# A change to a kernel

A Trainium2 kernel in Tile for eight cores. Each change is traced through the code before it is run; then its result is given, and at the end why.

## The inputs

From the reference program:

~~~python
D_MODEL = 1024
BATCH = 1
SEQ = 512
DEPTH = 2
GRID_W = 64
CTX_LEN = 256
N_MIXERS = 2
N_A_LAYERS = (DEPTH + N_MIXERS - 1) // N_MIXERS
N_B_LAYERS = DEPTH // N_MIXERS
DN_ALPHA = (2.0 * DEPTH) ** 0.25
DN_BETA = (8.0 * DEPTH) ** -0.25
LN_EPS = 1e-5
CHUNK = 128
ROWS_PER_CHUNK = CHUNK // GRID_W
A_WIDTH = D_MODEL
A_HEADS = 8
A_GROUP = A_WIDTH // A_HEADS
GLA_HEADS = 4
GLA_DK = D_MODEL // 2 // GLA_HEADS
GLA_DV = D_MODEL // GLA_HEADS
GLA_QK = GLA_HEADS * GLA_DK
GLA_V = GLA_HEADS * GLA_DV
GLA_GATE_RANK = 16
GLA_TAU = 16.0
GLA_CHUNK = 64
GLA_IN = 2 * GLA_QK + 2 * GLA_V + 2 * GLA_GATE_RANK
PEER_HEADS = 8
PEER_NKEYS = 128
PEER_EXPERTS = PEER_NKEYS * PEER_NKEYS
PEER_QDIM = 128
PEER_HALF = PEER_QDIM // 2
PEER_TOPK = 16
PEER_BLOCK = 128
kernel_name = "hybrid_chunkmlp_gla_peer_prefix_dit"
_drawn_inputs = setup_float32
def setup_float32(seed: int = 0) -> dict:
    key = jax.random.key(0)
    ks = jax.random.split(key, 24)
    f32 = jnp.float32
    def nrm(k, shape, s):
        return jax.random.normal(k, shape, f32) * s
    d = D_MODEL
    return {
        "x": nrm(ks[0], (BATCH, SEQ, d), 1.0),
        "c": nrm(ks[1], (BATCH, d), 1.0),
        "ctx": nrm(ks[2], (BATCH, CTX_LEN, d), 1.0),
        "c_ctx": nrm(ks[3], (d,), 1.0),
        "w_mod": nrm(ks[4], (DEPTH, d, 6 * d), 0.5 * d ** -0.5),
        "b_mod": nrm(ks[5], (DEPTH, 6 * d), 0.01),
        "ln_g": 1.0 + nrm(ks[6], (DEPTH, 2, d), 0.01),
        "ln_b": nrm(ks[7], (DEPTH, 2, d), 0.01),
        "a_w_in": nrm(ks[8], (N_A_LAYERS, d, 2 * A_WIDTH), d ** -0.5),
        "a_norm_g": 1.0 + nrm(ks[9], (N_A_LAYERS, A_WIDTH), 0.01),
        "a_norm_b": nrm(ks[10], (N_A_LAYERS, A_WIDTH), 0.01),
        "a_w_s": nrm(ks[11], (N_A_LAYERS, A_HEADS, CHUNK, CHUNK), CHUNK ** -0.5),
        "a_b_s": 1.0 + nrm(ks[12], (N_A_LAYERS, A_HEADS, CHUNK), 0.01),
        "a_w_out": nrm(ks[13], (N_A_LAYERS, A_WIDTH, d), DN_BETA * A_WIDTH ** -0.5),
        "b_w_in": nrm(ks[14], (N_B_LAYERS, d, GLA_IN), d ** -0.5),
        "b_w_gate": nrm(ks[15], (N_B_LAYERS, 2, GLA_GATE_RANK, GLA_QK), GLA_GATE_RANK ** -0.5),
        "b_gate_bias": nrm(ks[16], (N_B_LAYERS, 2, GLA_QK), 0.01),
        "b_gn_g": 1.0 + nrm(ks[17], (N_B_LAYERS, GLA_V), 0.01),
        "b_w_out": nrm(ks[18], (N_B_LAYERS, GLA_V, d), DN_BETA * GLA_V ** -0.5),
        "p_w_q": nrm(ks[19], (DEPTH, d, PEER_HEADS * PEER_QDIM), d ** -0.5),
        "p_keys": nrm(ks[20], (DEPTH, 2, PEER_NKEYS, PEER_HALF), PEER_HALF ** -0.5),
        "p_u": nrm(ks[21], (DEPTH, PEER_EXPERTS, d), d ** -0.5),
        "p_v": nrm(ks[22], (DEPTH, PEER_EXPERTS, d), DN_BETA),
    }
def setup_float32(seed=0):
    import zlib
    import numpy as np
    out = dict(_drawn_inputs(seed))
    spreads = {}
    factors = {'ctx': 6.189,
     'c_ctx': 8.0,
     'b_mod': 4.544,
     'a_norm_g': 37.309,
     'a_norm_b': 40.541,
     'a_b_s': 42.475,
     'b_w_gate': 3.952,
     'b_gate_bias': 8.0,
     'b_gn_g': 64.0}
    for name, (base, spread) in spreads.items():
        noise = np.random.default_rng([zlib.crc32(name.encode()), seed]).standard_normal(out[name].shape)
        drawn = base * np.exp(spread * noise) if base else spread * noise
        out[name] = __import__('jax').numpy.asarray(drawn.astype(out[name].dtype))
    for name, factor in factors.items():
        out[name] = (out[name] * factor).astype(out[name].dtype)
    return out
def setup_inputs():
    return {k: jnp.asarray(v).astype(jnp.bfloat16) for k, v in setup_float32(0).items()}
~~~

## The kernel

This version passes the check below. Parts that the changes do not touch are left out, as marked.

~~~python
import math
from concourse import mybir, bass
AF = mybir.ActivationFunctionType
OP = mybir.AluOpType
BF = mybir.dt.bfloat16
F32 = mybir.dt.float32
I32 = mybir.dt.int32
U16 = mybir.dt.uint16
GROUPS = [list(range(8))]
ALPHA = 4.0 ** 0.25
EPS = 1e-5
ALL8 = ("core_a", "core_b", "hbm")
NEG = -3.0e38
LAST = ((0, 512), (512, 768), (768, 1024))
def input_shard_spec():
    return {
                "w_mod": (None, None, ALL8),
        "b_mod": (None, ALL8),
        "a_norm_g": (None, ALL8),
        "a_norm_b": (None, ALL8),
        "a_w_s": (None, ALL8, None, None),
        "a_b_s": (None, ALL8, None),
        "b_gn_g": (None, ALL8),
        "p_u": (None, ALL8, None),
        "p_v": (None, ALL8, None),
    }
class K:
    def __init__(self, tc, ins, outs):
        self.tc, self.nc, self.ins, self.out = tc, tc.nc, ins, outs[0]
    def xchg(self, out, in_, stream=None, **kw):
        with self.tc.collective(replica_groups=GROUPS, shared_outs=[out], sems=1, stream=stream) as cc:
            (recv,) = cc.sems
            inc = cc.remote_dma_broadcast_einops(out, in_, remote_sem=recv, **kw)
            cc.wait_inc(recv, inc, acquire=[out])
    def xreduce(self, out, in_, pattern, stream=None):
        with self.tc.collective(replica_groups=GROUPS, shared_outs=[out], shared_ins=[in_], sems=1, stream=stream) as cc:
            (recv,) = cc.sems
            inc = cc.remote_dma_broadcast_einops(out, in_, remote_sem=recv, reduce=pattern, op=OP.add)
            cc.wait_inc(recv, inc, acquire=[out], acquire_for_writing=[in_])
    def bk(self):
        return self.psb.tile([128, 512], F32, name="bk", tag="bk")
    def sm(self, dt=F32):
        return self.pss.tile([128, 512 if dt == F32 else 1024], dt, name="sm", tag="sm")
    def table(self, name):
        self.nc.scalar.preload_act_table_set(name)
    def after(self, dst, src):
        self.nc.gpsimd.tensor_copy(dst, src)
    def consts(self, tp):
        nc, cp = self.nc, self.cp
        ii = tp.tile([128, 128], I32, name="ii")
        nc.gpsimd.iota(ii[:], [[1, 128]], base=0, channel_multiplier=0)
        pi = cp.tile([128, 1], I32, name="pi")
        nc.gpsimd.iota(pi[:], [[0, 1]], base=0, channel_multiplier=1)
        iof = tp.tile([128, 128], F32, name="iof")
        nc.vector.tensor_copy(iof[:], ii[:])
        pf = cp.tile([128, 1], F32, name="pf")
        nc.vector.tensor_copy(pf[:], pi[:])
        self.idf = cp.tile([128, 128], F32, name="idf")
        nc.vector.tensor_scalar(self.idf[:], iof[:], pf[:], None, OP.is_equal)
        self.idb = cp.tile([128, 128], BF, name="idb")
        nc.vector.tensor_copy(self.idb[:], self.idf[:])
        yield
        self.ik = cp.tile([128, 2, 128], I32, name="ik")
        nc.vector.tensor_copy(self.ik[:], ii[:].unsqueeze(1).to_broadcast([128, 2, 128]))
        jc = tp.tile([128, 1], F32, name="jc")
        nc.vector.tensor_scalar(jc[:], pf[:], 64.0, None, OP.is_ge)
        same = tp.tile([128, 128], F32, name="same")
        nc.vector.tensor_scalar(same[:], iof[:], 64.0, jc[:], OP.is_ge, OP.is_equal)
        self.gmask = cp.tile([128, 2, 128], F32, name="gmask")
        nc.vector.tensor_scalar(self.gmask[:, 0, :], iof[:], pf[:], None, OP.is_ge)
        nc.vector.tensor_scalar(self.gmask[:, 1, :], iof[:], pf[:], None, OP.is_le)
        nc.vector.tensor_mul(self.gmask[:], self.gmask[:], same[:].unsqueeze(1).to_broadcast([128, 2, 128]))
        self.csel = cp.tile([128, 2], F32, name="csel")
        nc.vector.tensor_copy(self.csel[:, 1:2], jc[:])
        nc.vector.tensor_scalar(self.csel[:, 0:1], jc[:], -1.0, 1.0, OP.mult, OP.add)
        self.gmex = cp.tile([128, 2, 128], F32, name="gmex")
        nc.vector.tensor_tensor(self.gmex[:], same[:].unsqueeze(1).to_broadcast([128, 2, 128]), self.gmask[:], OP.subtract)
        self.io8 = cp.tile([128, 128, 8], BF, name="io8")
        nc.vector.tensor_copy(self.io8[:], ii[:].unsqueeze(2).to_broadcast([128, 128, 8]))
        self.ones = cp.tile([128, 128], BF, name="ones")
        nc.vector.memset(self.ones[:], 1.0)
        self.inv256 = cp.tile([128, 128], BF, name="inv256")
        nc.vector.memset(self.inv256[:], 1.0 / 256.0)
        self.epst = cp.tile([128, 1], F32, name="epst")
        nc.vector.memset(self.epst[:], EPS)
        par = cp.tile([4, 1], I32, name="par")
        nc.vector.tensor_scalar(par[:], pi[0:4, :], 1, None, OP.bitwise_and)
        self.sel = cp.tile([4, 2], BF, name="sel")
        nc.vector.tensor_copy(self.sel[:, 1:2], par[:])
        nc.vector.tensor_scalar(self.sel[:, 0:1], self.sel[:, 1:2], -1.0, 1.0, OP.mult, OP.add)
    def vector_load(self):
        nc, cp, ins = self.nc, self.cp, self.ins
        rows = cp.tile([28, 128], BF, name="crows")
        nc.sync.dma_start(out=rows[0:8, :], in_=ins["c"][:, :].rearrange("o (k p) -> (o k) p", p=128))
        nc.sync.dma_start(out=rows[8:16, :], in_=ins["c_ctx"][:].rearrange("(k p) -> k p", p=128))
        nc.sync.dma_start(out=rows[16:28, :], in_=ins["b_mod"][:, :].rearrange("l (i p) -> (l i) p", p=128))
        return rows
    def vectors(self, rows):
        nc, cp, ins = self.nc, self.cp, self.ins
        ps = self.sm(BF)
        nc.tensor.transpose(ps[:, 0:28], rows[:], self.idb[0:28, 0:28])
        self.bm = cp.tile([128, 12], F32, name="bm")
        nc.vector.tensor_copy(self.bm[:], ps[:, 16:28])
        sc = cp.tile([128, 8, 2], F32, name="sc")
        nc.scalar.activation(sc[:].rearrange("p k g -> p g k"), ps[:, 0:16].rearrange("p (g k) -> p g k", g=2), AF.Silu)
        self.sc4 = cp.tile([128, 8, 4], BF, name="sc4")
        nc.vector.tensor_copy(self.sc4[:, :, 0:2], sc[:])
        nc.vector.tensor_sub(self.sc4[:, :, 2:4], sc[:], self.sc4[:, :, 0:2])
    def vectors2_load(self):
        nc, cp, ins = self.nc, self.cp, self.ins
        rows = cp.tile([67, 128], BF, name="vrows")
        nc.sync.dma_start(out=rows[64:65, :], in_=ins["a_norm_g"][:, :])
        nc.sync.dma_start(out=rows[65:66, :], in_=ins["a_norm_b"][:, :])
        nc.sync.dma_start(out=rows[66:67, :], in_=ins["b_gn_g"][:, :])
        nc.sync.dma_start(out=rows[0:32, :], in_=ins["ln_g"][:, :, :].rearrange("l j (k p) -> (l j k) p", p=128))
        nc.sync.dma_start(out=rows[32:64, :], in_=ins["ln_b"][:, :, :].rearrange("l j (k p) -> (l j k) p", p=128))
        return rows
    def vectors2(self, rows):
        nc, cp = self.nc, self.cp
        ps = self.sm(BF)
        nc.tensor.transpose(ps[:, 0:67], rows[:], self.idb[0:67, 0:67])
        self.vc = cp.tile([128, 67], F32, name="vc")
        nc.vector.tensor_copy(self.vc[:], ps[:, 0:67])
        self.lng = lambda l, j: self.vc[:, (l * 2 + j) * 8:(l * 2 + j) * 8 + 8]
        self.lnb = lambda l, j: self.vc[:, 32 + (l * 2 + j) * 8:32 + (l * 2 + j) * 8 + 8]
    def mod_load(self, l, gate=None):
        wm = self.modp.tile([128, 8, 768], BF, name="wm", tag="wm", bufs=1)
        for k in range(0, 8, 4):
            if gate is not None:
                self.after(wm[0:1, k, 0:1], gate)
            self.nc.sync.dma_start(out=wm[:, k:k + 4, :], in_=self.ins["w_mod"][l, k * 128:(k + 4) * 128, :].rearrange("(k p) c -> p k c", p=128))
        return wm
    def mod_layer(self, l, wm):
        nc = self.nc
        pm = self.modp.tile([128, 6, 4], F32, name=f"pm{l}")
        for kh in range(2):
            ps = self.sm() if l == 0 else self.bk()
            for i in range(6):
                for k in range(4 * kh, 4 * kh + 4):
                    nc.tensor.matmul(ps[:, 4 * i:4 * i + 4], lhsT=wm[:, k, i * 128:(i + 1) * 128], rhs=self.sc4[:, k, :], start=k % 4 == 0, stop=k % 4 == 3)
            pv = ps[:, 0:24].rearrange("p (i g) -> p i g", g=4)
            if kh == 0:
                nc.vector.tensor_copy(pm[:], pv)
                nc.vector.tensor_add(pm[:, :, 0:2], pm[:, :, 0:2], self.bm[:, 6 * l:6 * l + 6].unsqueeze(2).to_broadcast([128, 6, 2]))
            else:
                nc.vector.tensor_add(pm[:], pm[:], pv)
        mo = self.modp.tile([128, 6, 2], F32, name=f"mo{l}")
        nc.vector.tensor_add(mo[:], pm[:, :, 0:2], pm[:, :, 2:4])
        self.mo = mo
        mr = self.cp.tile([128, 6, 8, 2], F32, name=f"mr{l}")
        self.xchg(mr[:].rearrange("p a k g -> p (a k g)").rearrange("p (r f) -> p r f", r=8), mo[:].rearrange("p i g -> p (i g)"), repeat="R p f -> S p R f")
        return mr
    def mod_row(self, col, spans, t):
        nc = self.nc
        cb = [self.rowp.tile([128, 8, 128], BF, name="cb", tag="cb", bufs=4) for _ in range(2 if t.dtype == F32 else 1)]
        for g, a, b in spans:
            src = col[:, :, g:g + 1].to_broadcast([128, 8, b - a])
            nc.vector.tensor_copy(cb[0][:, :, a:b], src)
            if len(cb) > 1:
                nc.vector.tensor_tensor(cb[1][:, :, a:b], src, cb[0][:, :, a:b], OP.subtract)
        T = spans[-1][2]
        def go():
            for j in range(2):
                ps = self.sm()
                for k in range(4):
                    for i, c in enumerate(cb):
                        nc.tensor.matmul(ps[0:T, k * 128:(k + 1) * 128], lhsT=c[:, j * 4 + k, 0:T], rhs=self.idb[:], start=i == 0, stop=i == len(cb) - 1)
                nc.scalar.copy(t[:, j * 512:(j + 1) * 512], ps[0:T, :])
        return t, go
    def gb(self, l, j, sh, s, name):
        nc = self.nc
        G = self.cp.tile([128, 8, 2], F32, name=name + "G")
        B = self.cp.tile([128, 8, 2], F32, name=name + "B")
        g = self.lng(l, j).unsqueeze(2).to_broadcast([128, 8, 2])
        b = self.lnb(l, j).unsqueeze(2).to_broadcast([128, 8, 2])
        nc.vector.scalar_tensor_tensor(G[:], s, 1.0, g, OP.add, OP.mult)
        nc.vector.scalar_tensor_tensor(B[:], s, 1.0, b, OP.add, OP.mult)
        nc.vector.tensor_add(B[:], B[:], sh)
        return G, B
    def load_ut(self, l, gate=None, extra=None, e0=0, ne=0, egate=None):
        nc = self.nc
        UT = self.tabp.tile([128, 16, 8, 128], BF, name="UT", tag="UT", bufs=1)
        box, ring = {}, []
        self.box = box
        def load(us, et):
            nc.sync.dma_start(out=us, in_=self.ins["p_u"][l, et * 128:(et + 2) * 128, :].rearrange("(a p) d -> p a d", p=128))
        for i, et in enumerate(range(e0, e0 + ne, 2)):
            us = extra[:, 2 * i:2 * i + 2, :]
            self.after(us[0:1, 0, 0:1], egate)
            load(us, et)
            box[et] = us
        def unit(et):
            if et % 2 == 0 and et not in box:
                us = self.tabp.tile([128, 2, 1024], BF, name="ust", tag="ust", bufs=2)
                ring.append(et)
                if gate is not None and len(ring) <= 2:
                    self.after(us[0:1, 0, 0:1], gate)
                load(us[:], et)
                box[et] = us
            ps = self.sm(BF)
            for k in range(8):
                nc.tensor.transpose(ps[:, k * 128:(k + 1) * 128], box[et - et % 2][:, et % 2, k * 128:(k + 1) * 128], self.idb[:])
            nc.scalar.copy(UT[:, et].rearrange("p k e -> p (k e)"), ps[:])
        self.units = [lambda et=et: unit(et) for et in range(16)]
        return UT
    def fill(self, n=16):
        for u in self.units[:n]:
            u()
        self.units = self.units[n:]
    def load_ut2(self):
        self.UT = self.load_ut(1)
    def ut_extra(self, wov):
        for et in (4, 6):
            us = wov[:, 4 + et:6 + et, :]
            self.after(us[32:64, 0, 0:1], self.redl[:, 1023:1024])
            self.nc.sync.dma_start(out=us, in_=self.ins["p_u"][1, et * 128:(et + 2) * 128, :].rearrange("(a p) d -> p a d", p=128))
            self.box[et] = us
    def keys_load(self, l):
        nc = self.nc
        kn = self.cp.tile([128, 2, 64], BF, name=f"kn{l}")
        nc.sync.dma_start(out=kn[:], in_=self.ins["p_keys"][l].rearrange("h k d -> k h d"))
        return kn
    def load_keys(self, l):
# ... lines 224 to 227 left out
        if l == 1:
            kb = self.cp.tile([128, 128], BF, name="kb1")
            nc.vector.tensor_copy(kb[:], ps[:, 0:128])
            return kb
        kb = self.cp.tile([128, 256], BF, name=f"kb{l}")
# ... lines 233 to 236 left out
    def rstd(self, out, var, tp, nm):
        v = self.nc.vector
        shp = list(out.shape)
        a = tp.tile(shp, F32, name=nm + "a")
        t = tp.tile(shp, F32, name=nm + "t")
        z = tp.tile(shp, F32, name=nm + "z")
# ... lines 243 to 252 left out
    def ln_core(self, y, n, r0, r1, sfx="", have=False, act=True):
        nc = self.nc
        T = r1 - r0
        if have:
            st = self.st[r0:r1]
        else:
            st = self.lnp.tile([96, 2, 6], F32, name="st" + sfx)[r0:r1]
            for j in range(2):
                nc.vector.bn_stats(st[:, j, :], y[r0:r1, j * 512:(j + 1) * 512])
        mv = self.lnp.tile([96, 2], F32, name="mv" + sfx)[r0:r1]
        nc.vector.bn_aggr(mv, st.rearrange("p a b -> p (a b)"))
        rs = self.lnp.tile([96, 1], F32, name="rs" + sfx)[r0:r1]
        if act:
            lv = self.lnp.tile([96, 1], F32, name="lv" + sfx)[r0:r1]
            nc.scalar.activation(lv, mv[:, 1:2], AF.Ln, bias=self.epst[r0:r1, :])
            nc.scalar.activation(rs, lv, AF.Exp, scale=-0.5)
        else:
            v = nc.vector
            tt = self.lnp.tile([96, 3], F32, name="nt" + sfx)[r0:r1]
# ... lines 272 to 282 left out
    def load_lr(self, l, j, T):
        nc = self.nc
        lr = self.lnp.tile([96, 2, 1024], BF, name="lr")
        nc.sync.dma_start(out=lr[0:T, 0, :], in_=self.ins["ln_g"][l, j:j + 1, :].partition_broadcast(T))
        nc.sync.dma_start(out=lr[0:T, 1, :], in_=self.ins["ln_b"][l, j:j + 1, :].partition_broadcast(T))
        return lr
    def resid(self, n, lr, T, eng):
        nc = self.nc
        eng.tensor_mul(n[0:T, :], n[0:T, :], lr[0:T, 0, :])
        eng.tensor_add(n[0:T, :], n[0:T, :], lr[0:T, 1, :])
        return n
    def to_hT(self, n, r0, r1, G, B, hi, lo, h32):
        nc = self.nc
        T = r1 - r0
# ... lines 297 to 300 left out
        parts = [(0, 0, 64), (1, 64, 96)] if r0 == 0 and r1 == 96 else [(0, 0, 64)] if r0 == 0 else [(1, 0, 32)]
        pa = pp[1][:, 0:5 * T].rearrange("p (k t) -> p k t", t=T)
        tm = self.cp.tile([128, 5, 64], F32, name="tm")
        def scaled(dst):
            for k in range(3):
                for g, a, b in parts:
                    nc.scalar.activation(dst[:, k, a:b], o(k)[:, a:b], AF.Identity, bias=B[:, k, g:g + 1], scale=G[:, k, g:g + 1])
            for g, a, b in parts:
                bc = lambda x: x[:, 3:8, g:g + 1].to_broadcast([128, 5, b - a])
                nc.vector.tensor_tensor(tm[:, :, 0:b - a], pa[:, :, a:b], bc(G), OP.mult)
                nc.vector.tensor_tensor(dst[:, 3:8, a:b], tm[:, :, 0:b - a], bc(B), OP.add)
        scaled(hi)
# ... lines 313 to 316 left out
    def chunk_mlp(self, pool, rows, con):
        nc, ins = self.nc, self.ins
        vr = self.vectors2_load()
        ws = pool.tile([128, 128], BF, name="ws")
        nc.sync.dma_start(out=ws[:], in_=ins["a_w_s"][0, 0, :, :])
        xn = pool.tile([128, 6, 1024], BF, name="xn")
        nc.sync.dma_start(out=xn[:, 0:4], in_=ins["x"][0].rearrange("(t p) d -> p t d", p=128))
        wiv = pool.tile([128, 8, 128], BF, name="wiv")
        wiu = pool.tile([128, 8, 128], BF, name="wiu")
        wi_src = lambda c: ins["a_w_in"][0, :, bass.ds(self.pid * 128 + c, 128)].rearrange("(k p) c -> p k c", p=128)
        nc.sync.dma_start(out=wiv[:], in_=wi_src(1024))
        self.vectors(rows)
# ... lines 329 to 332 left out
        wsT = pool.tile([128, 128], BF, name="wsT")
# ... lines 334 to 336 left out
        cst = pool.tile([128, 128], F32, name="cst")
# ... lines 338 to 344 left out
        bsb = pool.tile([128, 128], BF, name="bsb")
        self.after(bsb[0:1, 0:1], mo)
        nc.sync.dma_start(out=bsb[:], in_=ins["a_b_s"][0, 0:1, :].partition_broadcast(128))
        xo = self.modp.tile([96, 1024], BF, name="xo")
        nc.sync.dma_start(out=xo[0:64, :], in_=ins["x"][0, bass.ds(self.pid * 64, 64), :])
        nc.sync.dma_start(out=xo[64:96, :], in_=ins["ctx"][0, bass.ds(self.pid * 32, 32), :])
        self.kn = [self.keys_load(l) for l in range(2)]
        wov = self.tabp.tile([128, 16, 1024], BF, name="V", tag="V", bufs=1)
# ... lines 353 to 355 left out
        xT = self.cp.tile([128, 8, 768], BF, name="he", tag="he", bufs=1)
        def xt(t):
            ps = self.sm(BF)
            for k in range(8):
                nc.tensor.transpose(ps[:, k * 128:(k + 1) * 128], xn[:, t, k * 128:(k + 1) * 128], self.idb[:])
            eng = nc.scalar.copy if t % 2 else nc.vector.tensor_copy
            eng(xT[:, :, t * 128:(t + 1) * 128], ps[:].rearrange("p (k t) -> p k t", t=128))
# ... lines 363 to 365 left out
        s1 = pool.tile([128, 8, 2], F32, name="s1p")
        nc.vector.tensor_scalar(s1[:], s, 1.0, None, OP.add)
        wsp = self.tabp.tile([128, 4, 8, 256], BF, name="wq", tag="wq", bufs=1)
# ... lines 369 to 372 left out
        def w32(c0, g, act):
            w = pool.tile([128, 8, 128], F32, name="w32", tag="w32", bufs=3)
            if act:
                for k in range(8):
                    nc.scalar.mul(w[:, k, :], w_in[c0][:, k, :], s1[:, k, g:g + 1])
            else:
                nc.gpsimd.tensor_mul(w[:], w_in[c0][:], bcs(g))
            return w
        def hi(c0, g, n=1):
            for k in range(0, 8, 8 // n):
                ks = slice(k, k + 8 // n)
                nc.vector.tensor_mul(whi[g][:, ks, c0:c0 + 128], w_in[c0][:, ks, :], bcs(g)[:, ks, :])
        def lo(c0, g, w, eng):
            eng.tensor_sub(wlo[g][:, :, c0:c0 + 128], w[:], whi[g][:, :, c0:c0 + 128])
        hi(128, 0, 2)
        wv = [w32(128, 0, False), w32(128, 1, True)]
        shs = pool.tile([128, 8, 4], BF, name="shs")
# ... lines 390 to 393 left out
        vg = pool.tile([128, 6, 128], F32, name="vg")
        stt = pool.tile([128, 6, 6], F32, name="stt")
        pv = {}
        def vmm(t, w):
            g = 0 if t < 4 else 1
            if w is whi:
                pv[t] = self.bk() if t < 4 else self.sm()
            for k in range(8):
                nc.tensor.matmul(pv[t][:, 0:128], lhsT=xT[:, k, t * 128:(t + 1) * 128], rhs=w[g][:, k, 128:256], start=w is whi and k == 0, stop=False)
# ... lines 403 to 408 left out
        bv = pool.tile([4, 2, 128], BF, name="bv")
# ... lines 410 to 433 left out
        str_ = pool.tile([128, 8, 36], F32, name="str")
        self.usr = pool.tile([128, 8, 192], BF, name="usr")
        self.xchg(str_[:], stt[:].rearrange("p a b -> p (a b)"), repeat="R p f -> S p R f")
        self.UT = self.load_ut(0, self.usr[0:1, 0, 0:1], wov[:, 8:16], 0, 8, str_[0:1, 0, 0:1])
        psc = self.sm()
        for k in range(8):
            nc.tensor.matmul(psc[:, 0:4], lhsT=wiu[:, k, :], rhs=shs[:, k, :], start=k == 0, stop=k == 7)
        bu = pool.tile([128, 4], F32, name="bu")
        nc.vector.tensor_copy(bu[:], psc[:, 0:4])
        bus = pool.tile([128, 2], F32, name="bus")
        nc.vector.tensor_add(bus[:], bu[:, 0:2], bu[:, 2:4])
        nc.vector.tensor_add(cst[:], cst[:], bsb[:])
        ug = pool.tile([128, 768], F32, name="ug")
        for g, (a, b) in enumerate(((0, 512), (512, 768))):
            ps = self.sm()
            for k in range(8):
# ... lines 450 to 453 left out
        self.g1[0], go = self.mod_row(mr[:, 2], ((0, 0, 64), (1, 64, 96)), self.modp.tile([96, 1024], F32, name="g1_0"))
        rows = [self.mod_row(mr[:, 5], ((g, 0, 128),), self.cp.tile([128, 1024], BF, name=f"g2_0{g}")) for g in range(2)]
        self.g2[0] = [r[0] for r in rows]
        self.GB2 = [self.gb(0, 0, mr[:, 3], mr[:, 4], "m02"), None]
        mv = pool.tile([128, 6, 2], F32, name="mv6")
        for t in range(6):
            nc.vector.bn_aggr(mv[:, t, :], str_[:, :, t * 6:(t + 1) * 6])
        rs = pool.tile([128, 6], F32, name="rs6")
        self.rstd(rs[:], mv[:, :, 1], pool, "r6")
        vn = pool.tile([128, 6, 128], F32, name="vn", tag="w32", bufs=3)
        vhi = pool.tile([128, 6, 128], BF, name="vhi")
        vlo = pool.tile([128, 6, 128], BF, name="vlo")
# ... lines 466 to 474 left out
        us = pool.tile([128, 768], F32, name="us", tag="w32", bufs=3)
# ... lines 476 to 486 left out
        uss = pool.tile([128, 8, 2, 96], BF, name="uss")
# ... lines 488 to 491 left out
        usr = self.usr
        self.xchg(usr[:], uss[:].rearrange("p s h t -> p s (h t)"), rearrange="R p S f -> S p R f")
        self.wq_load(0, usr[0:1, 0, 0:1])
        self.wm1 = self.mod_load(1, usr[0:1, 0, 0:1])
# ... lines 496 to 507 left out
    def ysum(self, pss, g1, x, T):
        nc = self.nc
        y = self.lnp.tile([96, 1024], F32, name="y")
        self.st = self.lnp.tile([96, 4, 6], F32, name="st")
        for j in range(4):
            cs = slice(j * 256, j * 256 + 256)
            nc.vector.tensor_mul(y[0:T, cs], pss[j][0:T, 0:256], g1[:, cs])
            nc.vector.scalar_tensor_tensor(y[0:T, cs], x[0:T, cs], ALPHA, y[0:T, cs], OP.mult, OP.add)
            nc.vector.bn_stats(self.st[0:T, j, :], y[0:T, cs])
        return y
    def mods1(self, mr):
        self.GB1 = self.gb(0, 1, mr[:, 0], mr[:, 1], "m11")
        self.GB2[1] = self.gb(1, 0, mr[:, 3], mr[:, 4], "m12")
    def rows1(self):
        mr = self.mr1
        self.g1[1], go1 = self.mod_row(mr[:, 2], ((0, 0, 64),), self.cp.tile([64, 1024], BF, name="g1_1"))
        t, go2 = self.mod_row(mr[:, 5], ((0, 0, 128),), self.cp.tile([128, 1024], BF, name="g2_1"))
        self.g2[1] = [t]
        return go1, go2
    def load_v(self, l, gate):
        V = self.tabp.tile([128, 16, 1024], BF, name="V", tag="V", bufs=1)
        for q in range(4):
            self.after(V[0:1, q * 4, 0:1], gate)
            self.nc.sync.dma_start(out=V[:, q * 4:(q + 1) * 4, :], in_=self.ins["p_v"][l, q * 512:(q + 1) * 512, :].rearrange("(e p) d -> p e d", p=128))
        return V
    def peer(self, l, n, lr, T, pool, mid):
        nc, ins = self.nc, self.ins
        hl = pool.tile([128, 2, 8, T], BF, name="hhl", tag="P", bufs=2)
        hi, lo, h32 = hl[:, 0], None, None
        if l == 0:
            lo, h32 = hl[:, 1], pool.tile([128, 8, T], F32, name="h32", tag="P", bufs=2)[:]
        self.to_hT(n, 0, T, *self.GB2[l], hi, lo, h32)
        he = self.cp.tile([128, 8, 8 * T], BF, name="he", tag="he", bufs=1)
        self.xchg(he[:], hi.rearrange("p k t -> p (k t)"), repeat="R p f -> S p R f")
        V = self.load_v(l, he[0:1, 0, 0:1])
        if l == 0:
# ... lines 544 to 550 left out
        qhl = pool.tile([128, 2, 2, 4 * T], BF, name="qhl", tag="Wr", bufs=2)
# ... lines 552 to 562 left out
        UT = self.UT
        G = pool.tile([128, 16, 8, T], BF, name="G")
# ... lines 565 to 583 left out
        if l == 0:
            Q, H = T, 8
            sEs = [wp.tile([T, 4, 2, 128], F32, name=f"sE{i}", tag="Ws", bufs=2) for i in range(2)]
# ... lines 587 to 597 left out
            v1 = wp.tile([T, 8, 2, 16], F32, name="v1")
            self.top16([(v1[:, h, p], sEs[h // 4][:, h % 4, p, :]) for h in range(8) for p in range(2)], wp, T, 128, NEG)
        else:
            Q, H = 128, 4
            sE = wp.tile([128, 8, 128], F32, name="sE", tag="Ws", bufs=2)
# ... lines 603 to 614 left out
            vs = wp.tile([128, 8, 16], F32, name="vs")
            self.top16([(vs[:, h], sE[:, h, :]) for h in range(8)], wp, 128, 128, NEG)
            v1 = wp.tile([128, 4, 2, 16], F32, name="v1")
# ... lines 618 to 620 left out
        idi = wp.tile([Q, H, 2, 16], I32, name="idi")
# ... lines 622 to 626 left out
        cs = wp.tile([Q, H, 50], F32, name="cs")
        ck = wp.tile([Q, H, 50], F32, name="ck")
        for dst, src, eng in ((cs, v1, nc.vector), (ck, idx, nc.gpsimd)):
            off = 0
            for a, na, nb in ((0, 1, 16), (1, 1, 8), (2, 1, 5), (3, 1, 4), (4, 1, 3), (5, 3, 2), (8, 8, 1)):
# ... lines 632 to 642 left out
        t16 = wp.tile([Q, H, 16], F32, name="t16")
        self.top16([(t16[:, h], cs[:, h, :]) for h in range(H)], wp, Q, 50, NEG)
        mx = t16[:, :, 0:1]
        msk = wp.tile([Q, H, 50], F32, name="msk")
        nc.vector.tensor_tensor(msk[:], cs[:], t16[:, :, 15:16].to_broadcast([Q, H, 50]), OP.is_ge)
        e16 = wp.tile([Q, H, 16], F32, name="e16")
        nc.vector.tensor_tensor(e16[:], t16[:], mx.to_broadcast([Q, H, 16]), OP.subtract)
        ec = cs
        nc.vector.tensor_tensor(ec[:], cs[:], mx.to_broadcast([Q, H, 50]), OP.subtract)
        nc.scalar.activation(e16[:], e16[:], AF.Exp)
        nc.scalar.activation(ec[:], ec[:], AF.Exp)
        Z = wp.tile([Q, H], F32, name="Z")
        nc.vector.tensor_reduce(Z[:], e16[:], mybir.AxisListType.X, OP.add)
        nc.vector.reciprocal(Z[:], Z[:])
        wb = wp.tile([Q, H, 50], BF, name="wb")
        nc.vector.tensor_tensor(wb[:], ec[:], Z[:].unsqueeze(2).to_broadcast([Q, H, 50]), OP.mult)
        wbi = wp.tile([Q, H, 50], I32, name="wbi")
# ... lines 660 to 663 left out
        p16 = wp.tile([Q, H, 16], F32, name="p16")
        self.top16([(p16[:, h], pk[:, h, :]) for h in range(H)], wp, Q, 50, 0.0)
        p16i = p16[:].bitcast(I32).rearrange("p h k -> p (h k)")
        un = wp.tile([Q, 3, H * 16], I32, name="msk", tag="msk")
# ... lines 668 to 670 left out
        ub = wp.tile([Q, 3, H * 16], BF, name="ub")
# ... lines 672 to 682 left out
        tl = wp.tile([128, 3, T], BF, name="tl")
        nc.vector.tensor_copy(tl[:], pst[:, 0:384].rearrange("p (a b) -> p a b", a=3)[:, :, 0:T])
        NG = T // 16
        order = [0, 1, 4, 5, 2, 3] if NG == 6 else list(range(NG))
        wr4 = self.tabp.tile([128, 4, 8, 256], BF, name="wq", tag="wq", bufs=1)
        Wr = {g: wr4[:, g] for g in range(4)}
        mm1(1)
        for g in order:
            if g >= 4:
                w = pool.tile([128, 8, 256], BF, name="Wr", tag="Wr", bufs=2)
                Wr[g] = w[:]
            Ws = wp.tile([128, 8, 16, 16], BF, name="Ws", tag="Ws", bufs=2)
            for t8 in range(2):
                t0 = g * 16 + t8 * 8
                A = wp.tile([128, 128, 8], BF, name="A", tag="A", bufs=2)
                B = wp.tile([128, 128, 8], BF, name="B", tag="B", bufs=2)
# ... lines 699 to 711 left out
                if g == order[0] and t8 == 0:
                    mm1(1)
            self.xchg(Wr[g], Ws[:].rearrange("p s i t -> p s (i t)"), rearrange="R p S f -> S p R f")
            mm1(1)
        self.Pq = {}
        mm1(len(left) - 1)
        self.start_P(order[0], G, Wr, pool, 0, 8)
        mm1(1)
        red = self.lnp.tile([96, 1024], BF, name="red")
        self.redl = red[32:64, :]
        self.start_P(order[0], G, Wr, pool, 8, 16)
        return G, Wr, red, V, wp
    def top16(self, rows, wp, Q, n, low):
        v = self.nc.vector
        for i in range(0, len(rows), 4):
            part = rows[i:i + 4]
            tmp = wp.tile([Q, 4, 128], F32, name="tk", tag="tk", bufs=1)
            for o, x in part:
                v.max(o[:, 0:8], x)
            for q, (o, x) in enumerate(part):
                v.match_replace(tmp[:, q, 0:n], o[:, 0:8], x, low)
            for q, (o, x) in enumerate(part):
                v.max(o[:, 8:16], tmp[:, q, 0:n])
    def start_P(self, g, G, Wr, pool, e0, e1):
        if g not in self.Pq:
            self.Pq[g] = pool.tile([128, 16, 8, 16], BF, name="P", tag="P", bufs=2)
        self.nc.vector.tensor_mul(self.Pq[g][:, e0:e1], G[:, e0:e1, :, g * 16:(g + 1) * 16], Wr[g][:, :, e0 * 16:e1 * 16].rearrange("p r (i t) -> p i r t", t=16))
    def values(self, l, gs, G, Wr, red, V, pool, nxt, hook=None, hj=0):
        nc = self.nc
        for q, g in enumerate(gs):
            P = self.Pq[g]
            n = gs[q + 1] if q + 1 < len(gs) else nxt
            pt = pool.tile([128, 1024], BF, name="pt", tag="pt", bufs=2)
            for j, (a, b) in enumerate(LAST if g == 3 else ((0, 512), (512, 1024))):
                cs = slice(a, b)
                ps = self.bk()
                for e in range(16):
                    nc.tensor.matmul(ps[:, 0:b - a], lhsT=P[:, e].rearrange("p r t -> p (r t)"),
                                     rhs=V[:, e, cs], start=e == 0, stop=e == 15)
                if j == 0 and n is not None:
                    self.start_P(n, G, Wr, pool, 0, 16)
                if j == hj and hook is not None:
                    hook()
                nc.vector.tensor_mul(pt[:, cs], ps[:, 0:b - a], self.g2[l][g // 4][:, cs])
                if g == 3:
                    self.xreduce(red[g * 16:(g + 1) * 16, cs], pt[:, cs], "R (S j) f -> S j f", stream=("red", "red2", "red3")[j])
            if g != 3:
                self.xreduce(red[g * 16:(g + 1) * 16, :], pt[:], "R (S j) f -> S j f", stream="red")
    def load_gla(self, gp):
        nc, ins = self.nc, self.ins
        wg = self.wg = gp.tile([128, 8, 576], BF, name="wg")
        nc.gpsimd.memset(wg[:, :, 512:576], 0.0)
        w = ins["b_w_in"][0]
        for o, c, n in ((128, self.head * 128 + 512, 128), (256, self.pid * 128 + 1024, 128), (0, self.head * 128, 128),
                        (384, self.pid * 128 + 2048, 128)):
            nc.sync.dma_start(out=wg[:, :, o:o + n], in_=w[:, bass.ds(c, n)].rearrange("(k p) c -> p k c", p=128))
        for d in range(2):
            nc.sync.dma_start(out=wg[:, :, 512 + 32 * d:528 + 32 * d], in_=w[:, 3072 + 16 * d:3088 + 16 * d].rearrange("(k p) c -> p k c", p=128))
        self.wgate = gp.tile([49, 256], BF, name="wgate")
# ... lines 771 to 774 left out
        self.gnh = gp.tile([128, 1], F32, name="gnh")
        nc.gpsimd.tensor_scalar(self.gnh[:], self.vc[:, 66:67], 0.5, None, OP.mult)
    def gla_front(self, n, r0, r1, he, hi, stream):
        self.to_hT(n, r0, r1, *self.GB1, hi, None, None)
        self.xchg(he, hi.rearrange("p k t -> p (k t)"), stream=stream, repeat="R p f -> S p R f")
    def proj(self, o, M, c0, rhs, ks=range(8)):
        for k in ks:
            self.nc.tensor.matmul(o, lhsT=self.wg[:, k, c0:c0 + M], rhs=rhs(k), start=k == 0, stop=k == 7)
    def gl_proj(self, NT, rhs, gp, nm, between=lambda: None):
        nc = self.nc
        glT = gp.tile([49, NT], BF, name="glT" + nm)
        nc.gpsimd.memset(glT[32:49, :], 1.0)
        ps = self.sm()
        self.proj(ps[0:64, 0:NT], 64, 512, rhs, range(4))
        between()
        self.proj(ps[0:64, 0:NT], 64, 512, rhs, range(4, 8))
        nc.vector.tensor_copy(glT[0:48, :], ps[0:48, 0:NT])
        return glT
    def gates(self, NT, glT, gp, nm):
        nc = self.nc
        sp = gp.tile([128, NT // 128, 2, 128], F32, name="sp" + nm)
        for t2 in range(NT // 256):
            ps = self.sm()
            for t in range(2):
                nc.tensor.matmul(ps[:, t * 256:(t + 1) * 256], lhsT=glT[0:49, (t2 * 2 + t) * 128:(t2 * 2 + t + 1) * 128],
                                 rhs=self.wgate[:], start=True, stop=True)
            nc.scalar.activation(sp[:, t2 * 2:t2 * 2 + 2].rearrange("p t d c -> p (t d c)"), ps[:], AF.Softplus, scale=-1.0)
        return sp
    def decays(self, NT, sp, gp, nm):
        nc = self.nc
        n = NT // 64
        ps = self.bk()
        for d in range(2):
            for t in range(NT // 128):
                nc.tensor.matmul(ps[:, d * n + 2 * t:d * n + 2 * t + 2], lhsT=sp[:, t, d, :], rhs=self.csel[:], start=True, stop=True)
        dec = gp.tile([128, 2, n], F32, name="dec" + nm)
        return dec, lambda: nc.scalar.activation(dec[:].rearrange("p d n -> p (d n)"), ps[:, 0:2 * n], AF.Exp, scale=-1.0 / 16)
    def tokmajor(self, src, n, dst):
        nc = self.nc
        ps = self.sm(BF)
        for t in range(n):
            nc.tensor.transpose(ps[:, t * 128:(t + 1) * 128], src[:, t * 128:(t + 1) * 128], self.idb[:])
        nc.vector.tensor_copy(dst.rearrange("p n c -> p (n c)"), ps[:, 0:n * 128])
    def gla_ctx(self, he, gp):
# ... lines 819 to 825 left out
        kf = gp.tile([128, 256], F32, name="kfc")
# ... lines 827 to 829 left out
        vT = gp.tile([128, 256], BF, name="vTc")
# ... lines 831 to 837 left out
        E = gp.tile([128, 2, 256], F32, name="Ec")
# ... lines 839 to 841 left out
        vt = gp.tile([128, 2, 128], BF, name="vtc")
        self.tokmajor(vT[:], 2, vt[:])
        ken = gp.tile([128, 2, 256], BF, name="kenc")
        nc.vector.tensor_mul(ken[:], E[:], kf[:].unsqueeze(1).to_broadcast([128, 2, 256]))
        ket = gp.tile([128, 4, 128], BF, name="ketc")
        self.tokmajor(ken[:].rearrange("p d t -> p (d t)"), 4, ket[:])
        self.S = [gp.tile([128, 128], F32, name=f"S{d}") for d in range(2)]
# ... lines 849 to 858 left out
    def gla(self, he, xres, wo, pool):
        nc, ins = self.nc, self.ins
# ... lines 861 to 865 left out
        kf = pool.tile([128, 512], F32, name="kf")
# ... lines 867 to 870 left out
        kin = pool.tile([128, 2, 512], BF, name="kin")
        ken = pool.tile([128, 2, 512], BF, name="ken")
        qin = pool.tile([128, 2, 512], BF, name="qin")
        ket = pool.tile([128, 2, 4, 128], BF, name="ket")
# ... lines 875 to 877 left out
        dec = pool.tile([128, 2, 8], F32, name="decl")
        def decx(d):
            nc.scalar.activation(dec[:, d], pb[d][:].rearrange("p (n c) -> p n c", c=64)[:, :, 63 if d == 0 else 0], AF.Exp, scale=-1.0 / 16)
        self.proj(psv[:], 128, 256, rhs, range(4, 8))
        vT = pool.tile([128, 512], BF, name="vT")
        vt = pool.tile([128, 4, 128], BF, name="vt")
        psq = self.bk()
        self.proj(psq[:], 128, 0, rhs)
        qf = pool.tile([128, 512], F32, name="qf")
        E2, E1 = [], []
        for d in range(2):
            E2.append(pool.tile([128, 512], F32, name="E", tag="E", bufs=4))
# ... lines 890 to 897 left out
        for d in range(2):
            E1.append(pool.tile([128, 512], F32, name="E", tag="E", bufs=4))
# ... lines 900 to 905 left out
        snd = pool.tile([128, 8, 2, 64], BF, name="snd")
        th = pool.tile([128, 512], F32, name="E", tag="E", bufs=4)
        Sb = pool.tile([128, 2, 8, 128], BF, name="Sb")
        KV = {}
        def kv(i, d):
            c = i if d == 0 else 7 - i
            KV[d] = self.sm()
            pr = slice((c % 2) * 64, (c % 2) * 64 + 64)
            nc.tensor.matmul(KV[d][:, 0:128], lhsT=ket[pr, d, c // 2, :], rhs=vt[pr, c // 2, :], start=True, stop=True)
        at = [None] * 4
        def att(m):
            ts = slice(m * 128, (m + 1) * 128)
            ps = self.sm()
            for d in range(2):
                nc.tensor.matmul(ps[:, d * 128:(d + 1) * 128], lhsT=kin[:, d, ts], rhs=qin[:, d, ts], start=True, stop=True)
            at[m] = pool.tile([128, 2, 128], BF, name="at", tag="at", bufs=4)
            nc.vector.tensor_tensor(at[m][:], ps[:, 0:256].rearrange("p (d c) -> p d c", d=2), self.gmask[:], OP.mult)
        for i in range(8):
# ... lines 924 to 926 left out
            for d in range(2):
                c = i if d == 0 else 7 - i
                S = self.S[d]
# ... lines 930 to 938 left out
        nc.vector.scalar_tensor_tensor(th[:], th[:], 1.0, psr[:, 0:512], OP.add, OP.mult)
        nc.scalar.activation(snd[:, :, 1, :], th[:].rearrange("p (s t) -> p s t", t=64), AF.Copy, scale=self.gnh[:])
        pso = self.bk()
        for m in range(4):
            ts = slice(m * 128, (m + 1) * 128)
            for d in range(2):
                nc.tensor.matmul(pso[:, ts], lhsT=vt[:, m, :], rhs=at[m][:, d], start=d == 0, stop=False)
            for d in range(2):
                for cc in range(2):
                    c = 2 * m + cc
                    cs = slice(c * 64, (c + 1) * 64)
                    nc.tensor.matmul(pso[:, cs], lhsT=Sb[:, d, c], rhs=qin[:, d, cs], start=False, stop=d == 1 and cc == 1)
        nc.vector.tensor_copy(snd[:, :, 0, :], pso[:, 0:512].rearrange("p (s t) -> p s t", t=64))
        rc = pool.tile([128, 8, 2, 64], BF, name="rc")
        self.xchg(rc[:].rearrange("p r a t -> p r (a t)"), snd[:].rearrange("p s a t -> p s (a t)"), rearrange="R p S f -> S p R f")
        self.table("natural_log_exp_and_others")
        self.fill(2)
        ov = rc[:, :, 0, :].rearrange("p (h f) t -> p h f t", f=2)
        rvw = rc[:, :, 1, :].rearrange("p (h f) t -> p h f t", f=2)
        psm = self.sm()
        for f in range(2):
            nc.tensor.matmul(psm[:, 0:256], lhsT=self.inv256[:], rhs=ov[:, :, f, :], start=f == 0, stop=f == 1)
        oc = pool.tile([128, 4, 2, 64], F32, name="oc")
        mub = psm[:, 0:256].rearrange("p (h t) -> p h t", t=64).unsqueeze(2).to_broadcast([128, 4, 2, 64])
        nc.vector.tensor_tensor(oc[:], ov, mub, OP.subtract)
        sq = pool.tile([128, 4, 2, 64], BF, name="sq")
        nc.scalar.activation(sq[:], oc[:], AF.Square)
        psv = self.sm()
        for f in range(2):
            nc.tensor.matmul(psv[:, 0:256], lhsT=self.inv256[:], rhs=sq[:, :, f, :], start=f == 0, stop=f == 1)
        nc.gpsimd.tensor_mul(oc[:], oc[:], rvw)
        ve = pool.tile([128, 256], F32, name="veg")
        lv = pool.tile([128, 256], F32, name="lvg")
        nc.scalar.activation(lv[:], psv[:, 0:256], AF.Ln, bias=self.epst[:])
        nc.scalar.activation(ve[:], lv[:], AF.Exp, scale=-0.5)
        self.fill(2)
        yr = pool.tile([128, 4, 2, 64], BF, name="yr")
        nc.vector.tensor_tensor(yr[:], oc[:], ve[:].rearrange("p (h t) -> p h t", t=64).unsqueeze(2).to_broadcast([128, 4, 2, 64]), OP.mult)
        pss = [self.bk() for _ in range(4)]
        for j in range(4):
            for r in range(8):
                nc.tensor.matmul(pss[j][0:64, 0:256], lhsT=yr[:, r // 2, r % 2, :], rhs=wo[:, r, j * 256:(j + 1) * 256],
                                 start=r == 0, stop=r == 7)
        return self.ysum(pss, self.g1[1], xres, 64)
    def wq_load(self, l, gate):
        self.wq = self.tabp.tile([128, 8, 1024], BF, name="wq", tag="wq", bufs=1)
        self.after(self.wq[0:1, 0, 0:1], gate)
        self.nc.sync.dma_start(out=self.wq[:], in_=self.ins["p_w_q"][l].rearrange("(k p) d -> p k d", p=128))
    def run(self):
        tc, nc, ins = self.tc, self.nc, self.ins
        self.pid = nc.sync.partition_id()
        self.head = nc.sync.snap(self.pid // 2)
        self.g1, self.g2 = [None, None], [None, None]
        def stage(name, side=None):
            return tc.alloc_tile_pool(name=name, bufs=1, side=side, reuse_waits="tile")
        def add_res(y, xres, red, r0, r1):
            nc.vector.scalar_tensor_tensor(y[r0:r1, :], xres[r0:r1, :], ALPHA, red[r0:r1, :], OP.mult, OP.add)
        def add_lat(y, xres, red):
            self.st = self.lnp.tile([96, 3, 6], F32, name="st3")
            for j, (a, b) in enumerate(LAST):
                nc.vector.scalar_tensor_tensor(y[0:64, a:b], xres[0:64, a:b], ALPHA, red[0:64, a:b], OP.mult, OP.add)
                nc.vector.bn_stats(self.st[0:64, j, :], y[0:64, a:b])
                yield
        ET = mybir.EngineType
        with tc.manual_schedule(engines={ET.PE, ET.Activation, ET.DVE}), \
                tc.sbuf_pool(name="cp", bufs=1) as self.cp, tc.sbuf_pool(name="lnp", bufs=1) as self.lnp, \
                tc.sbuf_pool(name="tabp", bufs=1) as self.tabp, \
                tc.psum_pool(name="psb", bufs=4) as self.psb, tc.psum_pool(name="pss", bufs=4) as self.pss:
            newy = lambda: self.lnp.tile([96, 1024], F32, name="y")
            newn = lambda: self.lnp.tile([96, 1024], F32, name="n")
            self.modp, pool = stage("modp", "right"), stage("mlp")
            self.rowp = self.modp
            rows = self.vector_load()
            self.wm0 = self.mod_load(0)
            con = self.consts(pool)
            next(con)
            y = self.chunk_mlp(pool, rows, con)
            n = newn()
            self.ln_core(y, n, 0, 96, have=True)
            self.fill(2)
            lr = self.load_lr(0, 0, 96)
            pool.release()
            pool = stage("peer0")
            def mid():
                self.mr1 = self.mod_layer(1, self.wm1)
                self.modp.release()
                return stage("wp0", "right")
            G, Wr, red, V, wp = self.peer(0, n, lr, 96, pool, mid)
            wp.release()
            gp = stage("gp", "right")
            self.load_gla(gp)
            lr = self.load_lr(0, 1, 64)
            self.load_ut2()
            self.rowp = gp
            gos = self.rows1()
            self.values(0, [0], G, Wr, red, V, pool, 1)
            for go in gos:
                go()
            self.values(0, [1, 4, 5], G, Wr, red, V, pool, 2)
            y = newy()
            self.values(0, [2], G, Wr, red, V, pool, 3)
            add_res(y, n, red, 64, 96)
            self.ln_core(y, n, 64, 96, "c", act=False)
            he = self.cp.tile([128, 8, 768], BF, name="he", tag="he", bufs=1)
            hel, hec = he[:, :, 256:768], he[:, :, 0:256]
            self.table("softplus")
            self.values(0, [3], G, Wr, red, V, pool, None,
                        lambda: self.gla_front(n, 64, 96, hec, gp.tile([128, 8, 32], BF, name="hic")[:], "ctx"), 1)
            more = self.gla_ctx(hec, gp)
            next(more)
            parts = add_lat(y, n, red)
            next(parts)
            next(more)
            self.table("natural_log_exp_and_others")
            wov = self.tabp.tile([128, 16, 1024], BF, name="V", tag="V", bufs=1)
            self.ut_extra(wov)
            for _ in parts:
                pass
            self.ln_core(y, n, 0, 64, have=True)
            self.fill(1)
            hil = gp.tile([128, 8, 64], BF, name="hil")
            self.to_hT(n, 0, 64, *self.GB1, hil[:], None, None)
            helv = he[:, :, 256:768]
            for i in range(2):
                self.xchg(helv[:, :, i * 256:(i + 1) * 256], hil[:, 4 * i:4 * i + 4].rearrange("p k t -> p (k t)"), stream=(None, "he2")[i], repeat="R p f -> S p R f")
            next(more)
            self.fill(3)
            next(more, None)
            self.table("softplus")
            xres = self.resid(n, lr, 64, nc.vector)
            pool.release()
            pool = stage("gla")
            wo = wov[:, 0:8]
            self.after(wo[0:1, 0, 0:1], hel[0:1, 0, 256:257])
            nc.sync.dma_start(out=wo, in_=ins["b_w_out"][0].rearrange("(k p) d -> p k d", p=128))
            self.wq_load(1, hel[0:1, 0, 256:257])
            self.fill(2)
            y = self.gla(hel, xres, wo, pool)
            n = newn()
            self.ln_core(y, n, 0, 64, have=True)
            self.fill(2)
            lr = self.load_lr(1, 0, 64)
            pool.release()
            gp.release()
            pool = stage("peer1")
            G, Wr, red, V, wp = self.peer(1, n, lr, 64, pool, lambda: stage("wp1", "right"))
            lr = self.load_lr(1, 1, 64)
            self.values(1, [0, 1, 2, 3], G, Wr, red, V, pool, None)
            y = newy()
            self.table("natural_log_exp_and_others")
            for _ in add_lat(y, n, red):
                pass
            rs = self.ln_core(y, None, 0, 64, have=True)
            fo = pool.tile([64, 1024], BF, name="fo")
            fr = pool.tile([64, 2, 8, 512], BF, name="G", tag="G")
            halves = [slice(0, 512), slice(512, 1024)]
            for cs in halves:
                nc.vector.scalar_tensor_tensor(n[0:64, cs], y[0:64, cs], rs[0], lr[0:64, 0, cs], OP.subtract, OP.mult)
            for j, cs in enumerate(halves):
                nc.vector.scalar_tensor_tensor(fo[:, cs], n[0:64, cs], rs[1], lr[0:64, 1, cs], OP.mult, OP.add)
                self.xchg(fr[:, j], fo[:, cs], stream=("red", None)[j], repeat="R p f -> S p R f")
                nc.sync.dma_start(out=self.out[0][:, cs].rearrange("(r p) d -> p r d", p=64), in_=fr[:, j])
            pool.release()
            wp.release()
def kernel(tc, ins, outs):
    K(tc, ins, outs).run()
~~~

## The check

Each version is built for the chip and then run in the instruction-level simulator with its race detector on. The run must end, and the outputs must be finite and agree with the reference within bounds. A version can fail by a data race, a semaphore race, a deadlock, NaN or inf, wrong values, a read of memory that it has not written, or a refusal by the build. The simulator fills memory that was never written with NaN and refuses most reads of bytes that still belong to an earlier tile. Tile gives a tile its slot at its first write; tiles of one tag take their slots in the order in which the code first writes them, while other ready work may be reordered; a deadlock over slots is found when the kernel is built. The race detector takes semaphore waits and drains, with what follows from them, as order. Queue order serves between TensorE's matmuls and transposes, except in the row-tile case below; on another engine it does not order a compute instruction's write after an earlier compute instruction's read, whatever the distance. It also counts as data races, when nothing orders them, two engines on one PSUM bank and 32-partition quadrant, reads included; two matmuls from different row tiles of one tiling mode into one bank and quadrant; and two Pool instructions in which different Q7 cores both read or both write the same 16 partitions, the cores being counted from each operand's start partition. A wait on an engine's compute instruction covers its earlier compute instructions. Most reads of SBUF or PSUM bytes last written under another tensor's name are refused, padding included.

## Change 1, to the kernel above

~~~diff
--- before.py
+++ after.py
@@ -1,5 +1,6 @@
 import math
 from concourse import mybir, bass
+from concourse.libnrt import PhysicalAddress, get_dma_mask_from_physical, logical_to_physical_core_id
 AF = mybir.ActivationFunctionType
 OP = mybir.AluOpType
 BF = mybir.dt.bfloat16
@@ -37,6 +38,27 @@
             (recv,) = cc.sems
             inc = cc.remote_dma_broadcast_einops(out, in_, remote_sem=recv, reduce=pattern, op=OP.add)
             cc.wait_inc(recv, inc, acquire=[out], acquire_for_writing=[in_])
+    def to_first(self, outs, ins, then):
+        tc = self.tc
+        route = {}
+        with tc.collective(replica_groups=GROUPS, shared_outs=[o[0] for o in outs], sems=len(outs)) as cc:
+            for arm in tc.SwitchCoreId([mybir.EngineType.Pool], n=128):
+                r = arm.logical % 8
+                me, to = (logical_to_physical_core_id(c, 0, trn_type="TRN2") for c in (arm.logical, arm.logical - r))
+                pa = PhysicalAddress.from_phys(to, node_id=0)
+                mask = get_dma_mask_from_physical(me, to)
+                route[arm.logical] = bin(mask).count("1")
+                for j, i in enumerate(ins):
+                    cc.remote_dma(outs[j][r], i, remote_sem=cc.sems[j], pid=pa.pnc, routing_id=pa.rid, dma_engine_mask=mask)
+                if r == 0:
+                    inc = 0
+                    for k in range(8):
+                        c = logical_to_physical_core_id(arm.logical + k, 0, trn_type="TRN2")
+                        inc += bin(get_dma_mask_from_physical(c, to)).count("1")
+                    for j in range(len(ins)):
+                        cc.wait_inc(cc.sems[j], inc, acquire=[o for o in outs[j]])
+            for j in range(len(ins)):
+                then(j)
     def bk(self):
         return self.psb.tile([128, 512], F32, name="bk", tag="bk")
     def sm(self, dt=F32):
@@ -1096,8 +1118,9 @@
                 nc.vector.scalar_tensor_tensor(n[0:64, cs], y[0:64, cs], rs[0], lr[0:64, 0, cs], OP.subtract, OP.mult)
             for j, cs in enumerate(halves):
                 nc.vector.scalar_tensor_tensor(fo[:, cs], n[0:64, cs], rs[1], lr[0:64, 1, cs], OP.mult, OP.add)
-                self.xchg(fr[:, j], fo[:, cs], stream=("red", None)[j], repeat="R p f -> S p R f")
-                nc.sync.dma_start(out=self.out[0][:, cs].rearrange("(r p) d -> p r d", p=64), in_=fr[:, j])
+            def store(j):
+                nc.sync.dma_start(out=self.out[0][:, halves[j]].rearrange("(r p) d -> p r d", p=64), in_=fr[:, j])
+            self.to_first([[fr[:, j, r] for r in range(8)] for j in range(2)], [fo[:, cs] for cs in halves], store)
             pool.release()
             wp.release()
 def kernel(tc, ins, outs):
~~~

### Trace

1. The diff, hunk by hunk.
 - Import hunk: brings in three routing helpers; no memory touched.
 - `to_first` hunk: a new collective with `shared_outs=[o[0] for o in outs]` and two semaphores. A `SwitchCoreId` on Pool has 128 arms. Each arm sends two `remote_dma`s, and only arms with `r == 0` hold `wait_inc`. `then(j)` runs after the switch.
 - `run` hunk: two `xchg` calls into `fr[:, j]` and the two stores go. `store(j)` and one `to_first` call with 16 destination slices of `fr` and two halves of `fo` come in. `fr` keeps tag "G" in pool `peer1`, and no PSUM is touched.

2. Shapes. `fr` is `[64, 2, 8, 512]` BF, so `fr[:, j, r]` is `[64, 512]`. `fo[:, cs]` is `[64, 512]` BF. Source and destination match for j = 0 and j = 1, and both are SBUF, which a DMA may access. `fr` takes 2*8*512*2 = 16384 bytes per partition. The earlier `G` at T = 64 takes 16*8*64*2 = 16384 bytes. The slot does not grow, so there is no space question.

3. Indices of the switch. Logical 0: r = 0, target 0. Middle: logical 3, r = 3, target 0, destination `fr[:, j, 3]` on core 0. Last core of the run: logical 7, r = 7, destination `fr[:, j, 7]` on core 0. Logical 127 has r = 7 and target 120. Arms with r = 0 look at `arm.logical + k` for k = 0..7, at most 120 + 7 = 127. Nothing runs out of range. `route` is only filled and never read.

4. Semaphore counts. Does core 0 wait for what arrives? Sender k uses `mask = get_dma_mask_from_physical(me, to)`. The receiver adds `bin(get_dma_mask_from_physical(c, to)).count("1")` over k = 0..7 with the same two physical ids. If each engine in the mask posts one increment, the sum is what eight sends deliver, the self-send included. The Trainium skill's DMA page says that each participating engine's last descriptor is a strongly ordered +1, landing only after that engine's data. It does not give the unit of this remote call's increment. Half 0 uses `cc.sems[0]` and half 1 uses `cc.sems[1]`, so increments of one half cannot fill the other's wait. The printed formula is consistent on both sides.

5. Is there a cycle? On core 0 Pool issues both sends before either wait. On cores 1..7 the arm ends after the sends, with no wait. No send depends on another core's `wait_inc`, so no cycle appears between the two halves.

6. Source bytes. Who writes `fo` before the sends? `nc.vector.scalar_tensor_tensor(fo[:, cs], n[0:64, cs], rs[1], lr[0:64, 1, cs], OP.mult, OP.add)` runs for both halves before `to_first`. The sends name `fo[:, cs]` as input, which gives a true dependency from DVE to Pool. `halves` is defined before `store` and does not change, so the late binding in `halves[j]` is harmless.

7. Write side on core 0. Can a remote write land in `fr` while `G` is still read there? `shared_outs` lists only `fr[:, 0, 0]` and `fr[:, 1, 0]`, not slices 1..7. All are parts of one tile, and a tile gets its slot as a whole. The slot must be free of `G`'s last readers, the `start_P` multiplies, before `fr` is first claimed. The claim on slice 0 therefore carries the slot wait for the entire tile. `fr` is also new here, with no earlier access under its own name that slices 1..7 would need to wait for. No definite race follows from the short list.

8. Read side on core 0. `wait_inc` runs with `acquire=[o for o in outs[j]]`, which names all eight slices of half j. The store reads `fr[:, j]`, which is exactly those eight slices. With the counts of step 4 the bytes have landed, and the acquisition is what the SP store depends on. Core 0 gets its data for j = 0 and j = 1.

9. Read side on cores 1..7. Who writes `fr` there? The former code was `self.xchg(fr[:, j], fo[:, cs], ..., repeat="R p f -> S p R f")`, a broadcast that filled `fr` on every core. The new send has one destination, `pid=pa.pnc, routing_id=pa.rid`, computed from `arm.logical - r`. For logical 1..7 that is always core 0. Core 3, for instance, sends two blocks away and receives none. No local instruction writes `fr` either: `fr = pool.tile(...)` is followed only by the sends and the store.

10. Does the store run on those cores? `for j in range(len(ins)): then(j)` stands outside `for arm in ...` and outside `if r == 0`. The switch names only `mybir.EngineType.Pool`, while `store` issues `nc.sync.dma_start(... in_=fr[:, j])` on SP. It is therefore in every core's SP stream. Core 3 reads all 64 partitions of `fr[:, 0]`, 8192 bytes each, and then `fr[:, 1]`.

11. What is in those bytes on core 3? The tile shares tag "G" with `G = pool.tile([128, 16, 8, T], BF, name="G")` in `peer`, in the same pool `peer1` with bufs=1. The slot last held `G`'s activations, consumed by `start_P`. `fr` is a new tile in that slot although its name string is the same. A tracer that walks all arms finds an acquire for `fr` in the r = 0 arms, so the build has a recorded writer. At run time core 3 takes an arm without it. Its store reads bytes that still belong to the earlier tile, which the simulator refuses.

12. Could the refusal be avoided because only core 0's output counts? The check refuses such a read when the instruction executes, before outputs are compared. If it were let through, cores 1..7 would store stale `G` values to `out`, which is wrong there. It would be harmless only if neither those cores' reads nor their outputs are examined.

13. Remaining places. `pool.release()` and `wp.release()` follow the stores as before. The removed streams ("red" and None) become the default stream. The last `xreduce` results are already consumed by `add_lat` on the path to `fo`, so data reaches the new sends through `red`, `y`, `n` and `fo`. No new operand touches PSUM.

14. Weighing. The sends, counts and core 0's read hold up in the printed lines. The store on cores 1..7 has no writer of `fr` on any schedule, since neither a remote nor a local write exists there. It outranks the uncertainty over the partial `shared_outs` list and over the increment unit. The forecast is a refused read of another tile's bytes at the final store on a core other than the first. The remaining doubt is whether a recorded acquire or a core-0-only comparison hides it.

Verdict before the run: it reads memory that it has not written, or goes out of bounds (chance of passing: 22 in 100).

### Result

The version read memory that it had not written, or went out of bounds.

~~~text
concourse.bass_interp.WorkerFailure: Worker process crashed during simulation: 2 (exit code 1), 3 (exit code 1), 4 (exit code 1), 5 (exit code 1), 6 (exit code 1), 7 (exit code 1), 8 (exit code 1)
Worker 2 raised RuntimeError: Attempt to read data for sbuf tensor G_3825 (id: 320) accessed memory that's potentially conflicting with
- G_3090 (line 586, id: 260)
(The other workers' errors are in this exception's `raised`, and on stderr.)
~~~

## Trying a fix

Steps 9 to 11 found it: G_3825 (id 320) is `fr`, G_3090 (line 586, id 260) is `G` in `peer`. Workers 2 to 8 are the seven cores with r != 0, whose store has no writer. Only the r == 0 arm may store, so Pool must issue it.

~~~diff
--- before.py
+++ after.py
@@ -58,6 +58,5 @@
                     for j in range(len(ins)):
                         cc.wait_inc(cc.sems[j], inc, acquire=[o for o in outs[j]])
-            for j in range(len(ins)):
-                then(j)
+                        then(j)
     def bk(self):
         return self.psb.tile([128, 512], F32, name="bk", tag="bk")
@@ -1120,5 +1119,5 @@
                 nc.vector.scalar_tensor_tensor(fo[:, cs], n[0:64, cs], rs[1], lr[0:64, 1, cs], OP.mult, OP.add)
             def store(j):
-                nc.sync.dma_start(out=self.out[0][:, halves[j]].rearrange("(r p) d -> p r d", p=64), in_=fr[:, j])
+                nc.gpsimd.dma_start(out=self.out[0][:, halves[j]].rearrange("(r p) d -> p r d", p=64), in_=fr[:, j])
             self.to_first([[fr[:, j, r] for r in range(8)] for j in range(2)], [fo[:, cs] for cs in halves], store)
             pool.release()
~~~

Cores 1 to 7 now only send, so none of them reads `fr`. On core 0 each store waits for its own arm's count, and both sends come before either store. The new risks are an unwritten `out` on seven cores, if those outputs are compared, a plain DMA inside an arm, and a wrong increment count that the first failure hid. The output question weighs most. Chance of passing: 62 in 100.

The patched version passed the check.

The run confirms that with the store in the `r == 0` arm no core reads `fr` unwritten; it was not run on a chip. The patch cures the fault. "so Pool must issue it" is too strong: it holds only while the switch names Pool alone; naming SP too and keeping the store on SP inside the arm would be another place to mend. Given up are the SP queue for the stores and any `out` on seven cores, whose absence the check accepts.

## Why change 1 failed

Only `r == 0` arms announce a count. A dependent after the join waits for the largest count over the arms, and the join pads the other arms up to it. The store on the other cores was therefore released with nothing landed, so the result was a refused read and not a hang. Before the change, the broadcast in `xchg` filled `fr` on every core. A chip would likewise read stale bytes and send them to `self.out` (not run).

The trace in hindsight. Steps 9 to 11 decided it and reached the true cause. They left out the join's padding, which explains why cores 1..7 did not hang.

Step 5 is false in "Pool issues both sends before either wait": here `wait_inc` on `cc.sems[j]` without `block_collective=True` executes nothing, so Pool has no wait there. Its finding of no cycle stands.

Step 12's doubt is settled: the read is refused on cores 1..7, and the patched version passes although those cores store nothing. The patched version keeps the mask sum of step 4 and the short `shared_outs` of step 7, so neither fails in the simulator.

To carry over. When a push to every core becomes a push to one core, check that each later read of the destination runs only on a core where something still writes it. A read after a core switch's join waits for the largest count over the arms; on a core whose arm announced less, the join's padding can release it with no data landed.
